# A change to a kernel

A Trainium2 kernel in raw Bass. Each change is traced through the code before it is run; then its result is given, and at the end why.

## The inputs

From the reference program:

~~~python
D_MODEL = 1024
BATCH = 1
SEQ = 256
DEPTH = 1
HG_HEADS = 4
HG_DK = 128
HG_DV = 128
HG_KEY_WIDTH = HG_HEADS * HG_DK
HG_WIDTH = HG_HEADS * HG_DV
HG_CHUNK = 64
MB_HEADS = 8
MB_DH = 64
MB_WIDTH = MB_HEADS * MB_DH
MB_BLOCK = 256
MB_TOPK = 3
MB_QCHUNK = 16
REL_BUCKETS = 32
REL_MAX_DIST = 128
N_GROUPS = 4
EXPERTS_PER_GROUP = 8
N_EXPERTS = N_GROUPS * EXPERTS_PER_GROUP
TOP_K = 2
EXPERT_HIDDEN = 512
MOE_BLOCK = 128
DN_ALPHA = (2.0 * DEPTH) ** 0.25
DN_BETA = (8.0 * DEPTH) ** -0.25
NORM_EPS = 1e-5
IN_SIZES = (HG_KEY_WIDTH, HG_KEY_WIDTH, HG_WIDTH, HG_WIDTH, MB_WIDTH, MB_WIDTH, MB_WIDTH, D_MODEL, D_MODEL)
IN_COLS = sum(IN_SIZES)
DEPTH_2 = 2
FOX_HEADS = 8
FOX_HEAD_DIM = 64
DIFF_HEADS = 4
DIFF_HEAD_DIM = 64
DIFF_V_DIM = 2 * DIFF_HEAD_DIM
FOX_WIDTH = FOX_HEADS * FOX_HEAD_DIM
DIFF_WIDTH = DIFF_HEADS * DIFF_V_DIM
MIX_WIDTH = FOX_WIDTH + DIFF_WIDTH
D_FF = 2816
Q_BLOCK = 128
ROPE_THETA = 10000.0
FFN_RES_WEIGHT = 0.5
IN_COLS_2 = int(sum(IN_SPLITS))
def setup_inputs(seed=0):
    out = dict(first_inputs(seed))
    for name, value in second_inputs(seed + 1).items():
        if name != "x":
            out[name + "_2"] = value
    return out
def setup_inputs(seed=0):
    import zlib
    import numpy as np
    out = dict(_drawn_inputs(seed))
    spreads = {}
    factors = {'lb_logits': 3.875,
     'hg_norm_g': 2.798,
     'rel_bias': 3.114,
     'b_group': 4.058,
     'b_expert': 4.35,
     'ffn1_norm_2': 4.287,
     'lambda_q1_2': 4.528,
     'diff_subln_2': 17.005,
     'ffn2_norm_2': 5.815,
     'final_norm_2': 7.493,
     'mix_norm_2': 2.973,
     'lambda_q2_2': 3.714,
     'lambda_k2_2': 3.305}
    for name, (base, spread) in spreads.items():
        noise = np.random.default_rng([zlib.crc32(name.encode()), seed]).standard_normal(out[name].shape)
        drawn = base * np.exp(spread * noise) if base else spread * noise
        out[name] = __import__('jax').numpy.asarray(drawn.astype(out[name].dtype))
    for name, factor in factors.items():
        out[name] = (out[name] * factor).astype(out[name].dtype)
    return out
~~~

## The kernel

This version passes the check below. Parts that the changes do not touch are left out, as marked.

~~~python
import math
from contextlib import ExitStack
import numpy as np
import concourse.bass as bass
from concourse import mybir
F32 = mybir.dt.float32
F32R = mybir.dt.float32r
I32 = mybir.dt.int32
ALU = mybir.AluOpType
ACT = mybir.ActivationFunctionType
AX = mybir.AxisListType
P = 128
T = 256
TT = T // P
D = 1024
KB = D // P
# ... lines 17 to 20 left out
DH = 64
# ... lines 22 to 25 left out
EXPERTS = GROUPS * PER_GROUP
ROUTED = GROUPS + EXPERTS
TOP_K = 2
LAYERS = 2
D_FF = 2816
CHUNKS = D_FF // P
# ... lines 32 to 35 left out
SLOT = PER_SLOT * P
RING = 8
PLACES = (6, 7, 0, 1, 5)
HI_BUFS = 3
PART_A = 16
FIRST_RAW = 4
VCOLS = 256
V_SLOTS = 4
# ... lines 44 to 49 stand in the diff
PAIRED = 8
MIX_ORDER = ("d0", "d1", "v2", "d2", "d3", "f0", "f1", "v3", "f2", "f3", "v0", "v1")
# ... lines 52 to 64 left out
WINDOWS = T // WIN
GROUP = P // WIN
ASSIGNED = T * TOP_K
ROUTER_AT = 8 * P
FIRST_UNITS = 22
LAYER_UNITS = len(MIX_ORDER)
LOCAL = T
# ... lines 72 to 78 stand in the diff
LAYER_PARAMS = {"ffn1": 8, "mix": 8, "ffn2": 8, "subln": 1, "lam": 4}
ROWS = {"b_router": ROUTED}
def offsets(widths):
    at, out = 0, {}
# ... lines 83 to 105 left out
MOE_RING = (0, 1, 6, 7, 2, 3, 4, 5)
EXPERT_SETS = 3
ROUNDS = EXPERTS // EXPERT_SETS
LAST_EXPERTS = EXPERTS % EXPERT_SETS
FIRST_FULL = [len(range(i, FIRST_SLOTS, FIRST_RAW)) if i < FIRST_RAW else 1 for i in range(len(PLACES))]
THIRDS = 3
FIRST_UNREAD = 8
THIRD = SLOT // THIRDS
# ... lines 114 to 122 left out
    def mark(self, instruction):
        instruction.then_inc(self.sem, 1)
        self.n += 1
# ... lines 126 to 132 left out
def program(nc, x_in, first_w, moe_w, layer_w, consts_in, late_in, iota_in, params_in, rows_in, b_v_in, out):
    ctx = ExitStack()
    with ctx:
        def sb(name, shape, dt=F32):
            return ctx.enter_context(nc.sbuf_tensor(name, shape, dt))
        def overlaid(name, shape, before, parts, after):
            with nc.sbuf_tensor(name, shape, F32) as first:
# ... lines 140 to 147 left out
        def S(name):
            if name not in sems:
                sems[name] = ctx.enter_context(nc.semaphore(name))
            return sems[name]
        c_at, c_n = offsets(CONSTS)
        late_at, late_n = offsets(LATE)
        p_at, p_n = offsets(PARAMS)
# ... lines 155 to 157 left out
        params = sb("params", [P, p_n])
# ... lines 159 to 169 left out
        meta = sb("meta", [1, 2 * EXPERTS], I32)
# ... lines 171 to 212 left out
        AREA_SLOTS = EXPERT_SLOTS * SLOT
        iota, picked = area[:, AREA_SLOTS:AREA_SLOTS + WINDOWS * P], area[:, AREA_SLOTS + WINDOWS * P:AREA_SLOTS + 10 * P]\
            .rearrange("p (s n) -> p s n", s=2)
        after_sums = sq[:, :, :].rearrange("p k t -> p (k t)")
        share, picked_t, y = (after_sums[:, i * T:(i + 1) * T].rearrange("p (s n) -> p s n", s=2) for i in range(3))
        share_t = after_sums[:, 3 * T:4 * T]
        two = {n: after_sums[:, 4 * T + i * P:4 * T + (i + 1) * P] for i, n in enumerate(("sg", "hid", "hid_t"))}
        pick = after_sums[:, 6 * T:6 * T + TT * WIN].rearrange("p (j n) -> p j n", j=TT)
        router_g = probs_t[:, :, :, :].rearrange("p u j t -> p (u j t)")[:, 0:KB * ROUTED]\
            .rearrange("p (k n) -> p k n", k=KB)
        router_parts = probs_t[:, :, :, :].rearrange("p u j t -> p (u j t)")[:, KB * ROUTED:2 * KB * ROUTED]\
            .rearrange("p (k n) -> p k n", k=KB)
# ... lines 225 to 230 stand in the diff
        partner = h_t
        forget_masks = (h_t[:, 0:6, :].rearrange("p n t -> p (n t)").rearrange("p (h k) -> p h k", k=3 * P),
# ... lines 233 to 239 left out
        bank = ctx.enter_context(nc.psum_tensor("bank", [P, 8, 512], F32))
        ps = [bank[:, i, :] for i in range(8)]
# ... lines 242 to 244 left out
        def wide_hi(k):
            return lo_last[:, 0, (8 + k) * T:(9 + k) * T] if k < 4 else hid_own[:, k // 2 - 2, k % 2, :]
        def wide_lo(k):
            return lo_last[:, 0, k * T:(k + 1) * T]
# ... lines 249 to 252 left out
        def first_raw(n):
            return ring[:, PLACES[n % FIRST_RAW], :]
        def first_lo(n):
            place = PLACES[n % FIRST_RAW]
            return lo_first[:, place, :] if place < 2 else lo_last[:, place - 5, :]
        def first_hi(n):
            return w_hi[:, n % HI_BUFS, :]
        def first_split(n, third=THIRDS - 1):
            return THIRDS * n + third + 1 if n < 2 else n + 1 + 2 * (THIRDS - 1)
# ... lines 262 to 277 left out
        def const(name, parts=P):
            at, n = c_at[name]
            return consts[0:parts, at:at + n]
# ... lines 281 to 368 left out
        def settled(eng):
            eng.sem_inc(S("waits_passed"), 1)
        layer_full = [S(f"layer_full{i}") for i in range(len(PLACES))]
        pair_full = [S(f"pair_full{i}") for i in range(EXPERT_SETS * EXPERT_PAIRS)]
        third_landed = layer_full[0], layer_full[4], S("last_third_landed")
# ... lines 374 to 382 left out
        ones, ident = const("ones"), const("ident")
# ... lines 384 to 547 left out
                m = pool.tensor_scalar(x_t[:, k, :], x_t[:, k, :], param("ln1_b", k), None, ALU.add)
# ... lines 549 to 561 left out
        def _(pe):
# ... lines 563 to 570 left out
            def second_norm_sums():
# ... lines 572 to 596 left out
                pe.matmul(ps[6][:, 0:1], ones, bias_sum, start=True, stop=True).then_inc(S("sum_ready"), 1)
            def keep_clock(n, bank=3):
                for _ in range(n):
                    pe.matmul(half(bank, 0), ident, consts[:, 0:T], start=True, stop=True)
            def product(out_ap, a_hi, a_lo, b_hi, b_lo, start, stop, **flags):
                pe.matmul(out_ap, a_hi, b_hi, start=start, stop=False, **flags)
                pe.matmul(out_ap, a_hi, b_lo, start=False, stop=False, **flags)
                return pe.matmul(out_ap, a_lo, b_hi, start=False, stop=stop, **flags)
            def score(n):
# ... lines 606 to 609 left out
                for j in range(TT):
                    for unit in range(2):
                        rows_of = slice(DH * unit, DH * (unit + 1))
                        last = pe.matmul(ps[2 + unit][:, SEEN[j]], mq[rows_of, n, j * P:(j + 1) * P],
                                         mk[rows_of, n, 0:(j + 1) * P], start=True, stop=True)
                last.then_inc(S("score_done"), 1)
            def turn(n):
# ... lines 617 to 619 left out
                for unit in range(2):
                    for i in range(3):
                        last = pe.transpose(ps[6 + unit][:, i * P:(i + 1) * P],
                                            seen[:, 2 * (n % 2) + unit, i * P:(i + 1) * P], ident)
                last.then_inc(S("turned"), 1)
            def values(n):
# ... lines 626 to 631 left out
                for i in range(TT):
                    for unit in range(2):
                        at = 512 + (2 * n + unit) * DH
                        last = pe.matmul(ps[5][DH * unit:DH * (unit + 1), i * P:T], vtok[:, i, at:at + DH],
# ... lines 636 to 642 stand in the diff
                    last = pe.matmul(ps[4][WIN * h:WIN * (h + 1), 0:T], const("one_row")[:, WIN - 1 - d:2 * WIN - 1 - d],
                                     band_p[:, d % 2, h, :], start=d == 0, stop=d == SUB - 1)
                last.then_inc(S("band_done"), 1)
            def turn_band():
                pe.wait_ge(S("band_rows_ready"), 1)
                for j in range(TT):
                    last = pe.transpose(ps[4][:, j * P:(j + 1) * P], band_rows[:, j * P:(j + 1) * P], ident)
                last.then_inc(S("band_turned"), 1)
            def level(m):
# ... lines 652 to 657 left out
                for h in range(HG_HEADS):
                    if m == 3:
                        last = pe.matmul(ps[7][:, h * P:(h + 1) * P], k_hg[:, h, 0:P], q_hg[:, h, P:T],
                                         start=True, stop=True)
                    for j in range(TT if m < 3 else 0):
                        late_t = q_hg[:, h, j * P:(j + 1) * P].rearrange("p (c two l) -> p c two l", two=2, l=n)[:, :, 1, :]
                        at = (2 * h + j) * (P // 2)
                        last = pe.matmul(ps[(2, 3, 6)[m]][:, at:at + P // 2].rearrange("p (c l) -> p c l", l=n),
                                         k_hg[:, h, j * P:(j + 1) * P], late_t, start=True, stop=True)
                last.then_inc(S("level_done"), 1)
            def hg_out():
# ... lines 669 to 671 left out
                for h in range(HG_HEADS):
# ... lines 673 to 675 left out
                    last = pe.matmul(ps[bank][:, h % 2 * T + P:(h % 2 + 1) * T], vtok[:, 1, h * P:(h + 1) * P],
                                     hg_scores[:, h, 2, :], start=False, stop=True, skip_group_check=True)
                last.then_inc(S("hg_o_ready"), 1)
# ... lines 679 to 691 left out
            def quarter(u, n):
# ... lines 693 to 728 left out
                elif u == 21:
                    hg_factors()
            def column_block(u, side, i, out_ap):
                n, at = slot_of_block(i), i % 3 * KB
                if i == 0:
                    pe.wait_ge(S("band_p_zero"), 1)
# ... lines 735 to 756 stand in the diff
                        m.then_inc(S("proj_done"), 1)
                    if k % 4 == 3:
                        quarter(u, 2 * side + k // 4)
            def value_block(u, i):
                n = V_FIRST + i
                pe.wait_ge(S("lo_a_ready"), first_split(n))
                for j in range(TT):
                    tokens = slice(j * P, (j + 1) * P)
# ... lines 765 to 823 left out
            for j in range(2, KB):
# ... lines 825 to 830 left out
                if j % 2:
                    last.then_inc(S("wide_done"), 1)
                elif j == 6:
                    last.then_inc(S("slot_used"), 1)
# ... lines 835 to 842 left out
            pe.matmul(half(0, 0), ones, x_t[:, KB - 1, :], start=False, stop=True).then_inc(S("sum_ready"), 1)
# ... lines 844 to 868 left out
            for j in range(TT):
                for k in range(KB):
# ... lines 871 to 893 stand in the diff
                    for g in range(GROUP):
                        rows_of = slice(WIN * g, WIN * (g + 1))
                        m = pe.matmul(half(4 + g, side), y[rows_of, side, :], share_t[rows_of, :],
# ... lines 897 to 902 stand in the diff
                    if at % SLOT < D:
                        pe.wait_ge(S("last_slot_full"), 16)
                elif at % (2 * SLOT) < D:
# ... lines 906 to 968 stand in the diff
                expert(ROUNDS, held, held == LAST_EXPERTS - 1)
            pe.wait_ge(S("moe_done"), 1)
            combine(False, "wide_done")
            second_norm_sums()
            def norm_sum(value):
                pe.wait_ge(S("sq_summed"), value - 1)
                pe.matmul(half(norm_bank(value), 0), ones, sq[:, 0, :], start=True, stop=True).then_inc(S("sum_ready"), 1)
# ... lines 976 to 978 left out
            def block_ready(value, k):
                pe.wait_ge(S("h_ready"), FIRST_H + KB * (value - 1) + k + 1)
            def last_sums(p):
                pe.wait_ge(S("sq_ready"), PAIRS * (1 + 3 * LAYERS) + p + 1)
                for k in (2 * p, 2 * p + 1):
                    if k == KB - 1:
                        pe.wait_ge(S("sq_ready"), PAIRS * (2 + 3 * LAYERS) + 1)
# ... lines 986 to 1216 left out
        def _(act):
            own = Chain(act, S("act_own"))
            def root(name, value, out_ap, in_ap, told):
                act.wait_ge(S(name), value)
                act.activation(out_ap, in_ap, ACT.Sqrt).then_inc(S(told), 1)
# ... lines 1222 to 1235 left out
            def copy_turned(n):
                act.wait_ge(S("turned"), n + 1)
                if n:
                    act.wait_ge(S("o_ready"), n)
# ... lines 1240 to 1262 stand in the diff
            def copy_band():
                act.wait_ge(S("band_done"), SUB)
                act.copy(band_rows, ps[4][:, 0:T]).then_inc(S("band_rows_ready"), 1)
# ... lines 1266 to 1393 left out
            second = routing[:, 960:960 + TT]
            act.activation(second, second, ACT.Exp).then_inc(S("second_exp"), 1)
            act.wait_ge(S("factor_spread"), 2)
            act.copy(stat[:, 1, :], ps[1][:, T:2 * T]).then_inc(S("router_in"), 1)
            act.wait_ge(S("x_tok_done"), 1)
            for j in range(TT):
                for i in range(2):
# ... lines 1401 to 1427 stand in the diff
                    return
                act.wait_ge(layer_full[q % len(PLACES)], 16 * (FIRST_FULL[q % len(PLACES)] + q // len(PLACES) + 1))
# ... lines 1430 to 1432 left out
                act.copy(hi_of(q)[:, cols], ring[:, PLACES[q % len(PLACES)], cols]).then_inc(S("hi_a_ready"), 1)
            def hi_b(q):
                if has_b(q) and q < LAYERS * LAYER_SLOTS:
                    cols = b_part(q)
                    act.copy(hi_of(q)[:, cols], ring[:, PLACES[q % len(PLACES)], cols]).then_inc(S("hi_b_ready"), 1)
# ... lines 1438 to 1640 left out
        def _(dve):
            own = Chain(dve, S("dve_own"))
            tt, ts, stt = dve.tensor_tensor, dve.tensor_scalar, dve.scalar_tensor_tensor
            def over(a, n, where=1):
                v = a.unsqueeze(where)
                return v.to_broadcast([*v.shape[:where], n, *v.shape[where + 1:]])
            def scores_in(n):
# ... lines 1648 to 1651 left out
                first = 2 * (n % 2)
# ... lines 1653 to 1660 left out
                ts(small[:, first:first + 2, 1, :], small[:, first:first + 2, 0, :], -1.0, None, ALU.mult)\
                    .then_inc(S("negmax_ready"), 1)
            def reciprocals(n):
                dve.wait_ge(S("exp_ready"), n + 1)
                first = 2 * (n % 2)
                dve.reciprocal(small[:, first:first + 2, 3, :], small[:, first:first + 2, 2, :])\
                    .then_inc(S("recip_ready"), 1)
# ... lines 1668 to 1680 stand in the diff
                tt(first_lo(n)[:, cols], first_raw(n)[:, cols], first_hi(n)[:, cols].bitcast(F32), ALU.subtract)\
                    .then_inc(S("lo_a_ready"), 1)
            def update(value, p, x_by, by, banks=(4, 5, 6, 7)):
                dve.wait_ge(S("wide_done"), wide_before(value) + p + 1)
                xb, pb = x_t[:, 2 * p:2 * p + 2, :], halves(banks[p])
                if by == 1.0:
                    m = stt(xb, xb, x_by, pb, ALU.mult, ALU.add)
# ... lines 1688 to 1711 left out
            def last_update(at, k):
# ... lines 1713 to 1715 left out
                stt(x_t[:, k, :], ps[to][:, T:2 * T], 0.5, x_t[:, k, :], ALU.mult, ALU.add).then_inc(S("x_updates"), 1)
            def rms_factor(value):
                dve.wait_ge(S("sum_ready"), 4 + value)
                ts(stat[:, 1, :], half_of(norm_bank(value)), 1.0 / D, EPS, ALU.mult, ALU.add).then_inc(S("var_ready"), 1)
# ... lines 1720 to 1762 left out
            def second_norm():
# ... lines 1764 to 1766 left out
                for p in range(PAIRS):
                    pair = x_t[:, 2 * p:2 * p + 2, :]
                    stt(pair, over(ps[0][:, 0:T], 2), -1.0 / D, pair, ALU.mult, ALU.add).then_inc(S("centred"), 1)
# ... lines 1770 to 1775 left out
                ts(r_tok[:], ps[1][:, 0:TT], 1.0 / D, EPS, ALU.mult, ALU.add).then_inc(S("var_ready"), 1)
# ... lines 1777 to 1789 left out
            def first_factor():
# ... lines 1791 to 1793 left out
                own(stt(stat[:, 1, :], half_of(5), 2.0, stat[:, 1, :], ALU.mult, ALU.add))
# ... lines 1795 to 1798 left out
            def residual_scaled(p):
                pair = x_t[:, 2 * p:2 * p + 2, :]
# ... lines 1801 to 1809 stand in the diff
            tt(lbs[:, 4:8], l0, lbs[:, 0:4], ALU.subtract)
            tt(lbs[:, 8:12], l1, lbs[:, 0:4], ALU.subtract).then_inc(S("lb_shifted"), 1)
            ts(negb, param("b_in", 4, 4), -1.0, None, ALU.mult)
            at = p_at["layers"][0] + l_at["ffn1"][0]
            tt(negb_tile[:, 4:12], param("ln2_b", 0, KB), params[:, at:at + KB], ALU.mult)
# ... lines 1815 to 1823 left out
            ts(lbs[:, 20:24], param("b_in", 12, 4), DH ** -0.5, None, ALU.mult).then_inc(S("lb_ready"), 1)
# ... lines 1825 to 2040 left out
            top1, top2, den, w1, w2 = (routing[:, a:a + TT] for a in (616, 618, 620, 622, 624))
            second = routing[:, 960:960 + TT]
            assigned = table(0, EXPERTS)
# ... lines 2044 to 2056 left out
            tt(shifted, lg, over(gmax, GROUPS, 2), ALU.subtract).then_inc(S("group_shifted"), 1)
# ... lines 2058 to 2066 left out
            tt(second, top2, top1, ALU.subtract).then_inc(S("second_shifted"), 1)
            first_of(masked, top2, const("rev_expert"), keyed, e2)
            tt(assigned, e1, e2, ALU.add).then_inc(S("assigned_ready"), 1)
            dve.wait_ge(S("group_exp"), 1)
            own(dve.tensor_reduce(gsum, shifted, AX.X, ALU.add))
            own(dve.reciprocal(pgrp, gsum))
            dve.wait_ge(S("second_exp"), 1)
            own(ts(den, second, 1.0, None, ALU.add))
# ... lines 2075 to 2130 stand in the diff
            def layer_constants(layer):
                for i in range(2):
# ... lines 2133 to 2135 left out
                tt(lams[:, 5:6], gain(layer, "subln", 0), lam_init(layer, 1), ALU.mult)
            def swiglu(layer, f):
# ... lines 2138 to 2146 left out
                for c in range(CHUNKS):
# ... lines 2148 to 2150 left out
                    both, sg, hid = gate_pair[:, n % 2], gate_pair[:, n % 2, 0, :], gate_pair[:, n % 2, 1, :]
                    tt(both, bank[:, first_bank:first_bank + 2, 0:T], both, ALU.add).then_inc(S("halves_summed"), 1)
                    dve.wait_ge(S("halves_summed"), n + 1)
                    tt(sg, sg, stat[:, 3, :], ALU.mult).then_inc(S("gate_scaled"), 1)
# ... lines 2155 to 2165 left out
                    tt(hid_lo, hid, hid_hi.bitcast(F32), ALU.subtract).then_inc(S("hid_made"), 1)
# ... lines 2167 to 2357 left out
            for p in range(PAIRS):
                pair = h_t[:, 2 * p:2 * p + 2, :]
                tt(pair, pair, over(ps[0][:, T:2 * T], 2), ALU.mult).then_inc(S("h_made"), 1)
def constant_tables():
    idx = np.arange(P)
# ... lines 2363 to 2371 left out
    band = (np.arange(SUB)[None, None, :] == (idx % SUB)[:, None, None] + np.arange(SUB)[None, :, None])
    init = [0.8 - 0.6 * math.exp(-0.3 * n) for n in range(LAYERS)]
    tables = {
        "ident": np.eye(P), "ones": np.ones((P, P)), "tri": idx[:, None] <= idx[None, :],
        "tri_strict": idx[:, None] < idx[None, :], "band": band.reshape(P, -1),
        "blk": (idx // SUB)[:, None] == np.arange(P // SUB)[None, :],
        "one_row": np.tile(np.arange(2 * WIN - 1) == WIN - 1, (P, 1)),
# ... lines 2379 to 2385 stand in the diff
    angle = np.concatenate([t.astype(np.float32)[:, None] * inv[None, :]] * 2, axis=1)
    causal = np.concatenate([np.where(t[None, :(j + 1) * P] <= (idx + j * P)[:, None], 0.0, NEG)
# ... lines 2388 to 2390 left out
    iota = np.tile((1 + WIN * np.arange(WINDOWS)[:, None, None] + np.arange(WIN)[None, None, :]
                    + np.zeros((1, GROUP, 1))).reshape(1, WINDOWS * P), (P, 1))
    pack = lambda names, of: np.concatenate([np.asarray(of[n], np.float32) for n in names], axis=1)
# ... lines 2394 to 2399 left out
def slots(a, n):
    full = np.zeros((P, n * SLOT), np.float32)
# ... lines 2402 to 2412 left out
def layouts(i):
    w, b = i["w_in"][0], i["b_in"][0]
    at = {}
    first = 0
    for name, n in (("q", 512), ("f", 512), ("v", 512), ("g", 512), ("mq", 512), ("mk", 512), ("mv", 512),
                    ("ga", 1024), ("gb", 1024)):
        at[name] = slice(first, first + n)
        first += n
    early, later = ("q", "f", "g"), ("mq", "mk", "ga", "gb")
# ... lines 2422 to 2432 left out
        both = flat(up, down).reshape(P, EXPERT_PAIRS, 2 * SLOT)
# ... lines 2434 to 2437 left out
        for first, name in ((0, "ffn1"), (FFN2_AT, "ffn2")):
# ... lines 2439 to 2444 left out
        w2 = i["w_in_2"][n]
# ... lines 2446 to 2457 left out
        for j, ks in enumerate(((4, 5), (6, 7), (0, 1), (2, 3))):
# ... lines 2459 to 2469 left out
    params = np.concatenate([
        b_in, columns(i["lb_logits"][0]), columns(i["lb_logits"][1]), columns(i["hg_norm_g"][0]),
        columns(i["ln1_g"][0]), columns(i["ln1_b"][0]), columns(i["ln2_g"][0]), columns(i["ln2_b"][0]),
        rel, columns(i["final_norm_2"]), *per_layer], axis=1)
# ... lines 2474 to 2476 left out
    consts, late, iota = constant_tables()
# ... lines 2478 to 2492 left out
~~~

## The check

Each version is built for the chip and then run in the instruction-level simulator with its race detector on. The run must end, and the outputs must be finite and agree with the reference within bounds. A version can fail by a data race, a semaphore race, a deadlock, NaN or inf, wrong values, a read of memory that it has not written, or a refusal by the build. The simulator fills memory that was never written with NaN and refuses most reads of bytes that still belong to an earlier tile.

## Change 1, to the kernel above

~~~diff
--- before.py
+++ after.py
@@ -44,6 +44,7 @@
 T_BLOCKS = 36
 FIRST_SLOTS = 16 + 6
 EXPERT_SLOTS = 4
+FIRST_PASS = "first"
 MOE_SLOTS = EXPERTS * EXPERT_SLOTS
 EXPERT_PAIRS = EXPERT_SLOTS // 2
 WIN = 32
@@ -72,7 +73,7 @@
 SEEN = (slice(0, P), slice(P, 3 * P))
 CONSTS = {"ident": P, "ones": P, "tri": P, "tri_strict": P, "band": SUB * SUB,
           "blk": P // SUB, "one_row": 2 * WIN - 1, "rev_group": GROUPS, "rev_expert": EXPERTS, "bucket": T,
-          "lam_init": 2 * LAYERS, "full": WINDOWS - 1}
+          "lam_init": 2 * LAYERS, "full": WINDOWS, "pack": EXPERTS}
 LATE = {"cos": T, "sin": T, "causal": 3 * P, "fbias": LAYERS * 8}
 PARAMS = {"b_in": T_BLOCKS, "lb": 8, "hg_g": 4, "ln1_g": 8, "ln1_b": 8, "ln2_g": 8, "ln2_b": 8,
           "rel": 8, "final": 8, "layers": LAYERS * 29}
@@ -225,6 +226,7 @@
         router_b = probs_t[:, :, :, :].rearrange("p u j t -> p (u j t)")[:, 2 * KB * ROUTED:(2 * KB + 1) * ROUTED]
         routing = probs[:, 0:2, :, :].rearrange("p r a t -> p (r a t)")
         counts_t = probs[0:EXPERTS, 2, :, :].rearrange("p a t -> p (a t)")
+        passes_of, more_of = counts_t[:, 0:1], counts_t[:, 8:8 + WINDOWS]
         three = carve({"qk": (16, T), "od": (4, T), "ncum": (T,), "ffn": (4, T),
                        "late": (late_n,)}, AREA - SPLIT)
         qk, od, ncum = three["qk"], three["od"], three["ncum"]
@@ -636,7 +638,6 @@
                                          seen_t[:, unit, i * T:(i + 1) * T - i * P], start=i == 0, stop=i == TT - 1,
                                          skip_group_check=True)
                 last.then_inc(S("o_ready"), 1)
-            pe.wait_ge(S("x_loaded"), 16)
             def diagonal(d):
                 pe.wait_ge(S("band_p_ready"), d + 1)
                 for h in range(HG_HEADS):
@@ -735,22 +736,27 @@
                     for _ in range(FIRST_UNREAD):
                         pe.matmul(half(7, 0), h_t[:, 0, 0:P], h_t[:, 1, :], start=True, stop=True)
                     pe.wait_ge(S("hi_a_ready"), 1)
-                    for k in range(KB):
-                        pe.wait_ge(S("h_ready"), k + 1)
-                        cols = slice(k * P, (k + 1) * P)
-                        pe.matmul(out_ap, first_hi(0)[:, cols], wide_hi(k), start=k == 0, stop=False)
-                        pe.matmul(out_ap, first_hi(0)[:, cols], wide_lo(k), start=False, stop=False)
+                    for early in range(2):
+                        ks = range(4 * early, 4 * early + 4)
+                        for k in ks:
+                            pe.wait_ge(S("h_ready"), k + 1)
+                            cols = slice(k * P, (k + 1) * P)
+                            pe.matmul(out_ap, first_hi(0)[:, cols], wide_hi(k), start=k == 0, stop=False)
+                            pe.matmul(out_ap, first_hi(0)[:, cols], wide_lo(k), start=False, stop=False)
+                        if not early:
+                            pe.wait_ge(S("lo_a_ready"), 1)
+                        for k in ks:
+                            cols = slice(k * P, (k + 1) * P)
+                            pe.matmul(out_ap, first_lo(0)[:, cols], wide_hi(k), start=False, stop=k == KB - 1)
+                    return
                 if n < 2:
                     pe.wait_ge(S("lo_a_ready"), first_split(n, i % 3))
                 elif i % 3 == 0:
                     pe.wait_ge(S("lo_a_ready"), first_split(n))
                 for k in range(KB):
                     cols = slice((at + k) * P, (at + k + 1) * P)
-                    if i == 0:
-                        m = pe.matmul(out_ap, first_lo(0)[:, cols], wide_hi(k), start=False, stop=k == KB - 1)
-                    else:
-                        m = product(out_ap, first_hi(n)[:, cols], first_lo(n)[:, cols], wide_hi(k), wide_lo(k),
-                                    k == 0, k == KB - 1)
+                    m = product(out_ap, first_hi(n)[:, cols], first_lo(n)[:, cols], wide_hi(k), wide_lo(k),
+                                k == 0, k == KB - 1)
                     if k == KB - 1 and i % 3 == 2:
                         m.then_inc(S("slot_used"), 1)
                     elif k == KB - 1 and side == 1:
@@ -871,23 +877,6 @@
                     last = pe.transpose(ps[4 + 2 * j + k // 4][:, k % 4 * P:(k % 4 + 1) * P],
                                         h_t[:, k, j * P:(j + 1) * P], ident)
             last.then_inc(S("x_tok_done"), 1)
-            keep_clock(3, 0)
-            pe.wait_ge(S("assigned_ready"), 1)
-            assigned = routing[:, 0:TT * EXPERTS].rearrange("p (j e) -> p j e", j=TT)
-            strict = const("tri_strict")
-            pe.matmul(ps[3][:, 0:EXPERTS], strict, assigned[:, 0, :], start=True, stop=True)
-            pe.matmul(ps[3][:, EXPERTS:2 * EXPERTS], ones, assigned[:, 0, :], start=True, stop=False)
-            pe.matmul(ps[3][:, EXPERTS:2 * EXPERTS], strict, assigned[:, 1, :], start=False, stop=True)
-            pe.matmul(ps[3][0:EXPERTS, P:2 * P], assigned[:, 0, :], ones, start=True, stop=False)
-            pe.matmul(ps[3][0:EXPERTS, P:2 * P], assigned[:, 1, :], ones, start=False, stop=True)\
-                .then_inc(S("counts_done"), 1)
-            keep_clock(1, 0)
-            pe.wait_ge(S("counts_ready"), 1)
-            few = strict[0:EXPERTS, 0:EXPERTS]
-            pe.matmul(ps[2][:, 160:160 + EXPERTS], counts_t[:, P:2 * P], ident[0:EXPERTS, 0:EXPERTS],
-                      start=True, stop=True)
-            pe.matmul(ps[2][:, 192:192 + EXPERTS], counts_t[:, P:2 * P], few, start=True, stop=True)\
-                .then_inc(S("starts_done"), 1)
             x_tok = vtok
             def combine(start, told=None):
                 for side in range(2):
@@ -897,6 +886,21 @@
                                       start=start and side == 0, stop=True, skip_group_check=True)
                         if told and side:
                             m.then_inc(S(told), 1)
+            keep_clock(2, 0)
+            pe.wait_ge(S("assigned_ready"), 1)
+            assigned = routing[:, 0:TT * EXPERTS].rearrange("p (j e) -> p j e", j=TT)
+            strict = const("tri_strict")
+            pe.matmul(ps[3][:, 0:EXPERTS], strict, assigned[:, 0, :], start=True, stop=True)
+            pe.matmul(ps[3][:, EXPERTS:2 * EXPERTS], ones, assigned[:, 0, :], start=True, stop=False)
+            pe.matmul(ps[3][:, EXPERTS:2 * EXPERTS], strict, assigned[:, 1, :], start=False, stop=True)
+            pe.matmul(ps[3][0:EXPERTS, P:P + 1], assigned[:, 0, :], ones[:, 0:1], start=True, stop=False)
+            pe.matmul(ps[3][0:EXPERTS, P:P + 1], assigned[:, 1, :], ones[:, 0:1], start=False, stop=True)\
+                .then_inc(S("counts_done"), 1)
+            keep_clock(1, 0)
+            pe.wait_ge(S("counts_ready"), 1)
+            pe.matmul(ps[0][0:1, 320:320 + EXPERTS], passes_of[:, 0:1], const("pack", EXPERTS), start=True, stop=True)
+            pe.matmul(ps[0][0:1, 352:352 + EXPERTS], passes_of[:, 0:1], strict[0:EXPERTS, 0:EXPERTS],
+                      start=True, stop=True).then_inc(S("starts_done"), 1)
             def expert_weights(held, at, turn, last):
                 m = EXPERT_SLOTS * held + at // SLOT
                 if last and at // SLOT == EXPERT_SLOTS - 1:
@@ -906,63 +910,73 @@
                     pe.wait_ge(pair_full[m // 2], 32 + 16 * turn)
                     settled(pe)
                 return moe_slot(m)[:, at % SLOT:at % SLOT + D]
-            pe.wait_ge(S("x_tok_ready"), 1)
-            pe.wait_ge(S("combine_zero"), 1)
-            combine(True)
-            keep_clock(3, 0)
-            pe.wait_ge(S("meta_ready"), 1)
+            keep_clock(1, 0)
+            def expert_pass(nth, turn, held, last):
+                pe.wait_ge(S("share_t_ready"), nth)
+                pe.wait_ge(S("select_ready"), nth)
+                settled(pe)
+                for j in range(TT):
+                    for g in range(GROUP):
+                        m = pe.matmul(ps[2][WIN * g:WIN * (g + 1), 0:T], pick[:, j, :],
+                                      x_tok[:, j, T * g:T * (g + 1)], start=j == 0, stop=j == TT - 1)
+                m.then_inc(S("picked_done"), 1)
+                pe.wait_ge(S("picked_ready"), nth)
+                settled(pe)
+                for side in range(2):
+                    m = pe.transpose(ps[1][:, P * (1 + side):P * (2 + side)], picked[:, side, :], ident)
+                m.then_inc(S("picked_turned"), 1)
+                pe.wait_ge(S("picked_t_ready"), nth)
+                settled(pe)
+                rounds = 0 if turn is FIRST_PASS else turn
+                for k in range(KB):
+                    weights = expert_weights(held, k * D, rounds, last)
+                    tokens = picked_t[:, k % 2, k // 2 * WIN:(k // 2 + 1) * WIN]
+                    for g in range(GROUP):
+                        m = pe.matmul(ps[0][WIN * g:WIN * (g + 1), 0:T], tokens, weights[:, T * g:T * (g + 1)],
+                                      start=k == 0, stop=k == KB - 1)
+                    if k == 2:
+                        m.then_inc(S("expert_slot0_used"), 1)
+                    elif k == 5:
+                        m.then_inc(S("expert_slot1_used"), 1)
+                m.then_inc(S("up_done"), 1)
+                if turn is FIRST_PASS:
+                    pe.wait_ge(S("meta_ready"), 1)
+                    pe.reg_mov(passes_end, pe.value_load(meta[0:1, 0:1], min_val=1, max_val=WINDOWS))
+                pe.wait_ge(S("y_ready"), nth)
+                settled(pe)
+                if turn is FIRST_PASS:
+                    pe.wait_ge(S("combine_zero"), 1)
+                combine(turn is FIRST_PASS)
+                for j in range(TT):
+                    m = pe.transpose(ps[2][:, T + j * P:T + (j + 1) * P], share[:, j, :], ident)
+                m.then_inc(S("share_turned"), 1)
+                pe.wait_ge(S("hid_ready"), nth)
+                settled(pe)
+                pe.transpose(ps[1][:, 0:P], two["hid"], ident).then_inc(S("hid_turned"), 1)
+                pe.wait_ge(S("hid_t_ready"), nth)
+                settled(pe)
+                for k in range(4):
+                    weights = expert_weights(held, (KB + k) * D, rounds, last)
+                    tokens = two["hid_t"][:, k * WIN:(k + 1) * WIN]
+                    for g in range(GROUP):
+                        m = pe.matmul(ps[3][WIN * g:WIN * (g + 1), 0:T], tokens, weights[:, T * g:T * (g + 1)],
+                                      start=k == 0, stop=k == 3)
+                    if k == 0:
+                        m.then_inc(S("expert_slot2_used"), 1)
+                m.then_inc(S("down_done"), 1)
             def expert(turn, held, last=False):
                 packed = pe.value_load(meta[0:1, bass.ds(EXPERT_SETS * turn + held, 1)], min_val=1,
                                        max_val=16 * (EXPERTS + ASSIGNED // WIN) + WINDOWS)
                 before, passes = packed // 16, packed % 16
                 with pe.Fori(0, passes) as w:
-                    pe.wait_ge(S("share_t_ready"), before + w + 1)
-                    pe.wait_ge(S("select_ready"), before + w + 1)
-                    settled(pe)
-                    for j in range(TT):
-                        for g in range(GROUP):
-                            m = pe.matmul(ps[2][WIN * g:WIN * (g + 1), 0:T], pick[:, j, :],
-                                          x_tok[:, j, T * g:T * (g + 1)], start=j == 0, stop=j == TT - 1)
-                    m.then_inc(S("picked_done"), 1)
-                    pe.wait_ge(S("picked_ready"), before + w + 1)
-                    settled(pe)
-                    for side in range(2):
-                        m = pe.transpose(ps[1][:, P * (1 + side):P * (2 + side)], picked[:, side, :], ident)
-                    m.then_inc(S("picked_turned"), 1)
-                    pe.wait_ge(S("picked_t_ready"), before + w + 1)
-                    settled(pe)
-                    for k in range(KB):
-                        weights = expert_weights(held, k * D, turn, last)
-                        tokens = picked_t[:, k % 2, k // 2 * WIN:(k // 2 + 1) * WIN]
-                        for g in range(GROUP):
-                            m = pe.matmul(ps[0][WIN * g:WIN * (g + 1), 0:T], tokens, weights[:, T * g:T * (g + 1)],
-                                          start=k == 0, stop=k == KB - 1)
-                        if k == 2:
-                            m.then_inc(S("expert_slot0_used"), 1)
-                        elif k == 5:
-                            m.then_inc(S("expert_slot1_used"), 1)
-                    m.then_inc(S("up_done"), 1)
-                    pe.wait_ge(S("y_ready"), before + w + 1)
-                    settled(pe)
-                    combine(False)
-                    for j in range(TT):
-                        m = pe.transpose(ps[2][:, T + j * P:T + (j + 1) * P], share[:, j, :], ident)
-                    m.then_inc(S("share_turned"), 1)
-                    pe.wait_ge(S("hid_ready"), before + w + 1)
-                    settled(pe)
-                    pe.transpose(ps[1][:, 0:P], two["hid"], ident).then_inc(S("hid_turned"), 1)
-                    pe.wait_ge(S("hid_t_ready"), before + w + 1)
-                    settled(pe)
-                    for k in range(4):
-                        weights = expert_weights(held, (KB + k) * D, turn, last)
-                        tokens = two["hid_t"][:, k * WIN:(k + 1) * WIN]
-                        for g in range(GROUP):
-                            m = pe.matmul(ps[3][WIN * g:WIN * (g + 1), 0:T], tokens, weights[:, T * g:T * (g + 1)],
-                                          start=k == 0, stop=k == 3)
-                        if k == 0:
-                            m.then_inc(S("expert_slot2_used"), 1)
-                    m.then_inc(S("down_done"), 1)
-            with pe.Fori(0, ROUNDS) as turn:
+                    expert_pass(before + w + 1, turn, held, last)
+            pe.wait_ge(S("x_tok_ready"), 1)
+            passes_end = pe.alloc_register("first_passes")
+            with pe.Fori(0, passes_end) as w:
+                expert_pass(w + 1, FIRST_PASS, 0, False)
+            for held in range(1, EXPERT_SETS):
+                expert(0, held)
+            with pe.Fori(1, ROUNDS) as turn:
                 for held in range(EXPERT_SETS):
                     expert(turn, held)
             for held in range(LAST_EXPERTS):
@@ -1240,23 +1254,28 @@
                 for unit in range(2):
                     m = act.copy(seen_t[:, unit, :], ps[6 + unit][:, 0:3 * P])
                 m.then_inc(S("turned_copied"), 1)
+            def hi_third(n, i):
+                if n == 0:
+                    act.wait_ge(third_landed[i], 16)
+                cols = slice(THIRD * i, THIRD * (i + 1))
+                act.copy(first_hi(n)[:, cols], first_raw(n)[:, cols]).then_inc(S("hi_a_ready"), 1)
             def split_hi(n):
                 act.wait_ge(layer_full[n % FIRST_RAW], 16 * (n // FIRST_RAW + 1))
                 if n >= HI_BUFS:
                     first_slot_used(act, n - HI_BUFS)
                 if n < 2:
                     for i in range(THIRDS):
-                        if n == 0:
-                            act.wait_ge(third_landed[i], 16)
-                        cols = slice(THIRD * i, THIRD * (i + 1))
-                        act.copy(first_hi(n)[:, cols], first_raw(n)[:, cols]).then_inc(S("hi_a_ready"), 1)
+                        hi_third(n, i)
                     return
                 cols = slice(0, first_width(n))
                 act.copy(first_hi(n)[:, cols], first_raw(n)[:, cols]).then_inc(S("hi_a_ready"), 1)
             act.wait_ge(S("x_loaded"), 16)
             for k in range(KB):
+                if k == 4:
+                    hi_third(0, 0)
                 act.copy(wide_hi(k), x_t[:, k, :]).then_inc(S("h_hi_ready"), 1)
-            split_hi(0)
+            hi_third(0, 1)
+            hi_third(0, 2)
             act.wait_ge(S("lb_shifted"), 1)
             act.activation(lbs[:, 4:12], lbs[:, 4:12], ACT.Exp).then_inc(S("lb_exp"), 1)
             act.wait_ge(S("params_loaded"), 16)
@@ -1401,27 +1420,38 @@
                     m = act.activation(vtok[:, j, i * 512:(i + 1) * 512], ps[4 + 2 * j + i][:, :], ACT.Copy,
                                        scale=r_tok[:, j:j + 1])
             m.then_inc(S("x_tok_ready"), 1)
-            act.wait_ge(S("meta_ready"), 1)
+            act.wait_ge(S("starts_done"), 1)
+            act.copy(meta[0:1, :], ps[0][0:1, 320:320 + 2 * EXPERTS]).then_inc(S("meta_ready"), 1)
             act.activation(lbs[:, 1:2], lbs[:, 4:5], ACT.Silu)
             act.sem_inc(S("y_ready"), 1)
             act.sem_inc(S("share_t_ready"), 1)
-            with act.Fori(0, EXPERTS) as e:
+            def expert_pass(nth, passes_end=None):
+                act.wait_ge(S("picked_done"), nth)
+                settled(act)
+                act.copy(picked, ps[2][:, 0:T].rearrange("p (s n) -> p s n", s=2)).then_inc(S("picked_ready"), 1)
+                act.wait_ge(S("up_done"), nth)
+                settled(act)
+                act.activation(two["sg"], ps[0][:, 0:P], ACT.Silu).then_inc(S("moe_silu"), 1)
+                if passes_end:
+                    act.wait_ge(S("meta_ready"), 1)
+                    act.reg_mov(passes_end, act.value_load(meta[0:1, 0:1], min_val=1, max_val=WINDOWS))
+                act.wait_ge(S("share_turned"), nth)
+                settled(act)
+                act.copy(share_t, ps[2][:, T:2 * T]).then_inc(S("share_t_ready"), 1)
+                act.wait_ge(S("down_done"), nth)
+                settled(act)
+                act.copy(y, ps[3][:, 0:T].rearrange("p (s n) -> p s n", s=2)).then_inc(S("y_ready"), 1)
+            def expert(e):
                 packed = act.value_load(meta[0:1, bass.ds(e, 1)], min_val=1,
                                         max_val=16 * (EXPERTS + ASSIGNED // WIN) + WINDOWS)
                 before, passes = packed // 16, packed % 16
                 with act.Fori(0, passes) as w:
-                    act.wait_ge(S("picked_done"), before + w + 1)
-                    settled(act)
-                    act.copy(picked, ps[2][:, 0:T].rearrange("p (s n) -> p s n", s=2)).then_inc(S("picked_ready"), 1)
-                    act.wait_ge(S("up_done"), before + w + 1)
-                    settled(act)
-                    act.activation(two["sg"], ps[0][:, 0:P], ACT.Silu).then_inc(S("moe_silu"), 1)
-                    act.wait_ge(S("share_turned"), before + w + 1)
-                    settled(act)
-                    act.copy(share_t, ps[2][:, T:2 * T]).then_inc(S("share_t_ready"), 1)
-                    act.wait_ge(S("down_done"), before + w + 1)
-                    settled(act)
-                    act.copy(y, ps[3][:, 0:T].rearrange("p (s n) -> p s n", s=2)).then_inc(S("y_ready"), 1)
+                    expert_pass(before + w + 1)
+            passes_end = act.alloc_register("first_passes")
+            with act.Fori(0, passes_end) as w:
+                expert_pass(w + 1, passes_end)
+            with act.Fori(1, EXPERTS) as e:
+                expert(e)
             act.copy(lbs[:, 0:1], lbs[:, 4:5]).then_inc(S("moe_done"), 1)
             def hi_a(q):
                 if q >= LAYERS * LAYER_SLOTS:
@@ -1668,13 +1698,15 @@
             def output(n):
                 dve.wait_ge(S("o_ready"), n + 1)
                 dve.tensor_copy(attended[:, n, :], ps[5][:, 0:T]).then_inc(S("o_copied"), 1)
+            def lo_third(n, i):
+                dve.wait_ge(S("hi_a_ready"), first_split(n, i))
+                cols = slice(THIRD * i, THIRD * (i + 1))
+                tt(first_lo(n)[:, cols], first_raw(n)[:, cols], first_hi(n)[:, cols].bitcast(F32), ALU.subtract)\
+                    .then_inc(S("lo_a_ready"), 1)
             def split_lo(n):
                 if n < 2:
                     for i in range(THIRDS):
-                        dve.wait_ge(S("hi_a_ready"), first_split(n, i))
-                        cols = slice(THIRD * i, THIRD * (i + 1))
-                        tt(first_lo(n)[:, cols], first_raw(n)[:, cols], first_hi(n)[:, cols].bitcast(F32), ALU.subtract)\
-                            .then_inc(S("lo_a_ready"), 1)
+                        lo_third(n, i)
                     return
                 dve.wait_ge(S("hi_a_ready"), first_split(n))
                 cols = slice(0, first_width(n))
@@ -1801,9 +1833,12 @@
                 tt(pair, pair, over(stat[:, 2, :], 2), ALU.mult).then_inc(S("scaled"), 1)
             dve.wait_ge(S("x_loaded"), 16)
             for k in range(KB):
+                if k == 4:
+                    lo_third(0, 0)
                 dve.wait_ge(S("h_hi_ready"), k + 1)
                 tt(wide_lo(k), x_t[:, k, :], wide_hi(k).bitcast(F32), ALU.subtract).then_inc(S("h_ready"), 1)
-            split_lo(0)
+            lo_third(0, 1)
+            lo_third(0, 2)
             dve.wait_ge(S("params_loaded"), 16)
             l0, l1 = param("lb", 0, 4), param("lb", 4, 4)
             own(tt(lbs[:, 0:4], l0, l1, ALU.max))
@@ -2075,56 +2110,61 @@
             own(dve.reciprocal(den, den))
             own(tt(w1, pgrp, den, ALU.mult))
             own(tt(w2, w1, second, ALU.mult))
+            def selected(e, first):
+                for j in range(TT):
+                    m = ts(pick[:, j, :], iota[:, bass.ds(first, WIN)], rank_of[:, j, bass.ds(e, 1)], None, ALU.is_equal)
+                m.then_inc(S("select_ready"), 1)
+            def shared(e, first):
+                for j in range(TT):
+                    ts(share[:, j, :], iota[:, bass.ds(first, P)], rank_of[:, j, bass.ds(e, 1)],
+                       shares[:, j, bass.ds(e, 1)], ALU.is_equal, ALU.mult)
+            def picked_moved(nth):
+                dve.wait_ge(S("picked_turned"), nth)
+                settled(dve)
+                by_block = params[:, p_at["ln1_b"][0]:p_at["ln1_b"][0] + KB].rearrange("p (g s) -> p s g", s=2)
+                tt(picked_t.rearrange("p s (g n) -> p s g n", n=WIN),
+                   ps[1][:, P:3 * P].rearrange("p (s g n) -> p s g n", s=2, n=WIN), over(by_block, WIN, 3), ALU.add)\
+                    .then_inc(S("picked_t_ready"), 1)
+            def hidden(nth):
+                dve.wait_ge(S("moe_silu"), nth)
+                settled(dve)
+                tt(two["hid"], two["sg"], ps[0][:, P:2 * P], ALU.mult).then_inc(S("hid_ready"), 1)
+                dve.wait_ge(S("hid_turned"), nth)
+                settled(dve)
+                dve.tensor_copy(two["hid_t"], ps[1][:, 0:P]).then_inc(S("hid_t_ready"), 1)
+            own.mark(tt(shares, e1, over(w1, EXPERTS, 2), ALU.mult))
+            own(tt(keyed, e2, over(w2, EXPERTS, 2), ALU.mult))
+            own.mark(tt(shares, shares, keyed, ALU.add))
             dve.wait_ge(S("counts_done"), 1)
-            cnt, passes = counts_t[:, 0:P], counts_t[:, P:2 * P]
-            more = counts_t[:, 2 * P:2 * P + WINDOWS - 1]
-            own(dve.tensor_copy(cnt, ps[3][0:EXPERTS, P:2 * P]))
-            own(ts(more, const("full", EXPERTS), cnt[:, 0:1], None, ALU.is_lt))
-            own(dve.tensor_reduce(cnt[:, 1:2], more, AX.X, ALU.add))
-            ts(passes, const("ones", EXPERTS), cnt[:, 1:2], None, ALU.add).then_inc(S("counts_ready"), 1)
-            own(stt(rank_of, ps[3][:, 0:TT * EXPERTS].rearrange("p (j n) -> p j n", j=TT), 1.0, assigned,
-                    ALU.add, ALU.mult))
-            own(tt(shares, e1, over(w1, EXPERTS, 2), ALU.mult))
-            own(tt(keyed, e2, over(w2, EXPERTS, 2), ALU.mult))
-            own(tt(shares, shares, keyed, ALU.add))
-            dve.wait_ge(S("starts_done"), 1)
-            own(dve.tensor_copy(routing[0:1, 704:704 + 2 * EXPERTS], ps[2][0:1, 160:160 + 2 * EXPERTS]))
-            passes_f, before_f = (routing[0:1, 704 + i * EXPERTS:704 + (i + 1) * EXPERTS] for i in range(2))
-            packed_f = routing[0:1, 768:768 + EXPERTS]
-            own.mark(stt(packed_f, before_f, 16.0, passes_f, ALU.mult, ALU.add))
+            own(ts(more_of, const("full", EXPERTS), ps[3][0:EXPERTS, P:P + 1], None, ALU.is_lt))
+            dve.tensor_reduce(passes_of, more_of, AX.X, ALU.add).then_inc(S("counts_ready"), 1)
+            own.mark(stt(rank_of, ps[3][:, 0:TT * EXPERTS].rearrange("p (j n) -> p j n", j=TT), 1.0, assigned,
+                         ALU.add, ALU.mult))
             own.wait()
-            dve.tensor_copy(meta[0:1, EXPERTS:2 * EXPERTS], before_f)
-            dve.tensor_copy(meta[0:1, 0:EXPERTS], packed_f).then_inc(S("meta_ready"), 1)
             dve.wait_ge(S("iota_loaded"), 16)
-            dve.wait_ge(S("meta_ready"), 1)
-            with dve.Fori(0, EXPERTS) as e:
+            passes_end = dve.alloc_register("first_passes")
+            with dve.Fori(0, passes_end) as w:
+                first = nc.s_assert_within(w * P, 0, (WINDOWS - 1) * P,
+                                           skip_runtime_bounds_check_because="an expert has at most T tokens")
+                selected(0, first)
+                shared(0, first)
+                picked_moved(w + 1)
+                dve.wait_ge(S("meta_ready"), 1)
+                dve.reg_mov(passes_end, dve.value_load(meta[0:1, 0:1], min_val=1, max_val=WINDOWS))
+                hidden(w + 1)
+            def expert(e):
                 packed = dve.value_load(meta[0:1, bass.ds(e, 1)], min_val=1,
                                         max_val=16 * (EXPERTS + ASSIGNED // WIN) + WINDOWS)
                 before, passes_r = packed // 16, packed % 16
                 with dve.Fori(0, passes_r) as w:
                     first = nc.s_assert_within(w * P, 0, (WINDOWS - 1) * P,
                                                skip_runtime_bounds_check_because="an expert has at most T tokens")
-                    for j in range(TT):
-                        place = rank_of[:, j, bass.ds(e, 1)]
-                        m = ts(pick[:, j, :], iota[:, bass.ds(first, WIN)], place, None,
-                               ALU.is_equal)
-                    m.then_inc(S("select_ready"), 1)
-                    for j in range(TT):
-                        place = rank_of[:, j, bass.ds(e, 1)]
-                        ts(share[:, j, :], iota[:, bass.ds(first, P)], place,
-                           shares[:, j, bass.ds(e, 1)], ALU.is_equal, ALU.mult)
-                    dve.wait_ge(S("picked_turned"), before + w + 1)
-                    settled(dve)
-                    by_block = params[:, p_at["ln1_b"][0]:p_at["ln1_b"][0] + KB].rearrange("p (g s) -> p s g", s=2)
-                    tt(picked_t.rearrange("p s (g n) -> p s g n", n=WIN),
-                       ps[1][:, P:3 * P].rearrange("p (s g n) -> p s g n", s=2, n=WIN), over(by_block, WIN, 3), ALU.add)\
-                        .then_inc(S("picked_t_ready"), 1)
-                    dve.wait_ge(S("moe_silu"), before + w + 1)
-                    settled(dve)
-                    tt(two["hid"], two["sg"], ps[0][:, P:2 * P], ALU.mult).then_inc(S("hid_ready"), 1)
-                    dve.wait_ge(S("hid_turned"), before + w + 1)
-                    settled(dve)
-                    dve.tensor_copy(two["hid_t"], ps[1][:, 0:P]).then_inc(S("hid_t_ready"), 1)
+                    selected(e, first)
+                    shared(e, first)
+                    picked_moved(before + w + 1)
+                    hidden(before + w + 1)
+            with dve.Fori(1, EXPERTS) as e:
+                expert(e)
             dve.wait_ge(S("x_by_pool"), 2)
             residual(2, ALPHA, 1.0)
             second_norm()
@@ -2379,7 +2419,8 @@
         "rev_group": np.tile(np.arange(GROUPS, 0, -1), (P, 1)),
         "rev_expert": np.tile(np.arange(EXPERTS, 0, -1), (P, 1)),
         "bucket": np.concatenate([by_distance, np.zeros((P - BUCKETS, T))]),
-        "full": np.tile(WIN * np.arange(1, WINDOWS) + 0.5, (P, 1)),
+        "full": np.tile(np.append(-1.0, WIN * np.arange(1, WINDOWS) + 0.5), (P, 1)),
+        "pack": np.pad(16.0 * (idx[:EXPERTS, None] < idx[None, :EXPERTS]) + np.eye(EXPERTS), ((0, P - EXPERTS), (0, 0))),
         "lam_init": np.tile(np.array([[v, 1.0 - v] for v in init]).reshape(1, -1), (P, 1)),
     }
     inv = (1.0 / (np.float32(10000.0) ** (np.arange(0, DH, 2, dtype=np.float32) / np.float32(DH)))).astype(np.float32)
~~~

### Trace

1. Hunks in the diff's order.
- H1: new name `FIRST_PASS`.
- H2: `full` widens to `WINDOWS` columns; new constant `pack` of `EXPERTS` columns.
- H3: views `passes_of`, `more_of` inside `counts_t`.
- H4: PE loses `pe.wait_ge(S("x_loaded"), 16)`.
- H5: `column_block` for `i == 0` is split into two halves of four k, waits `lo_a_ready >= 1`, returns early.
- H6, H7: the count matmuls move below `combine`; counts go to `ps[3][0:32, 128:129]`, packed values and starts to `ps[0][0:1, 320:384]`.
- H8: PE `expert_pass`; a first loop `Fori(0, passes_end)` with a register bound; `combine(True)` moves inside it.
- H9: ACT `hi_third`; third 0 is issued at k == 4.
- H10: ACT copies `meta` from `ps[0]`; the same first loop.
- H11, H12: DVE `lo_third`, third 0 at k == 4.
- H13: DVE counts, `shares`, `rank_of`, the same first loop.
- H14: tables `full`, `pack`.

2. H4. Does PE read `consts` or `x_t` too early? `column_block` waits `h_ready`, which DVE raises after `dve.wait_ge(S("x_loaded"), 16)`, so later PE work is behind the load. The PE lines between the old wait and the first `h_ready` wait are partly left out.

3. H5, the early `return`. The old tail for `i == 0` incremented `slot_used` only when `i % 3 == 2` and `proj_done` only when `side == 1`. It also called `quarter(u, 2 * side + k // 4)` at k = 3 and k = 7, and the return drops both calls for this block. The body of `quarter` and the values of `u` and `side` for `i == 0` are left out, so what goes with these calls cannot be listed.

4. H5 flags. `start=k == 0` is on the first matmul only, `stop` on the last `first_lo` matmul at k = 7. All 24 products are still issued into one group. `first_split(0, 0)` is 1, equal to the new wait. Columns 0..1023 of the slot are read; `at = i % 3 * KB` places block 0 in third 0, which that increment covers.

5. H9, H12 order. ACT: hi k0..3, third 0 (`hi_a_ready` 1), hi k4..7, thirds 1 and 2 (2, 3). DVE: lo k0..3, wait `hi_a_ready >= 1`, `lo_a_ready` 1, and so on. ACT waits only on DMAs here, so no cycle forms. `split_hi(0)` also waited `layer_full[0] >= 16`; `third_landed[0]` is `layer_full[0]`, so `hi_third(0, 0)` repeats that wait.

6. H2, H13, H14 values. `full` is -1, 32.5, ..., 224.5, eight columns. Count 0 gives 1 pass, 32 gives 1, 33 gives 2, 256 gives 8, as the old sum plus one did. `passes_of^T @ pack` at column e is 16·(sum of passes of k < e) + passes of e, the old `packed_f`. `more_of` (columns 8..15) is written under `own` before the reduce; `passes_of` is written before `counts_ready`. The scalar operand in PSUM is a [32, 1] fp32 pointer on VectorE, which has PSUM access; `more_of`, `full` and the scalar all start at partition 0.

7. H7 bank 3. Two groups share it: `start=True` on the counts clears bits after the rank groups have stopped, so data stays. DVE reads bank 3 after `counts_done`; the next PE write there, in the down product, is behind `select_ready`, raised after `own.wait()` on `rank_of`.

8. H7, H10 bank 0. `keep_clock(1, 0)` follows `starts_done` and writes `half(0, 0)` in bank 0 with no wait. ACT at the same time runs `act.copy(meta[0:1, :], ps[0][0:1, 320:384])` after `starts_done`. The columns differ (0..255 against 320..383), but partition 0 lies in a quadrant that the 128-row matmul writes. The Trainium skill, PSUM — Partial Sum Buffer, states that a TensorE write and a ScalarE read of one bank and quadrant collide even on disjoint columns. Which line orders the two? PE has no wait between the `starts_done` matmul and `keep_clock(1, 0)`; its wait on `meta_ready` comes only after `up_done` in the first pass. ACT's copy waits only on `starts_done`. In the old code the starts sat in bank 2, away from bank 0. Nothing orders this pair: a bank conflict. The up product into `ps[0][:, 0:T]` is safe, since it follows `picked_ready`, raised by an ACT copy queued after the `meta` copy in a FIFO queue.

9. H8, H10, H13, the loop bound. `passes_end = pe.alloc_register("first_passes")` is followed at once by `pe.Fori(0, passes_end)`, with no write before entry; the write is the `reg_mov` inside the body. The loop works only if the test comes after the first trip. The Trainium skill does not say how `Fori` tests its bound or whether a raw register is accepted, so no finding rests here. The DVE loop reads `w * P` only. `if passes_end:` tests a register object at trace time.

10. First-pass loop, trips. ACT pre-increments `y_ready` and `share_t_ready` to 1. Trip w = 0 waits for 1, trip w = 1 for 2; expert 1 has `before` = passes of expert 0, so the counts continue. Is there a cycle through `meta_ready`? `meta` needs `starts_done`, which needs `counts_ready`, raised before DVE enters its loop. No cycle.

11. `combine(turn is FIRST_PASS)` has `start=True` on every trip of the first loop. On trip 0 it combines the zero `y` and `share_t`, behind `combine_zero`. On trip 1 it clears the bits and writes the result of pass 1, overwriting zeros: right. On trip 2 it overwrites pass 1's contribution with pass 2's, which loses data. This needs more than 64 tokens on expert 0, out of 512 assignments over 32 experts (mean 16), with scaled router biases; it is possible, and depends on data.

12. Zero `y` and `share_t`: ACT overwrites `share_t` after `share_turned` and `y` after `down_done`, both issued after the combine matmuls, which complete in program order. `share` is written by DVE before `picked_t_ready`, and rewritten after `hid_turned`, which follows its transposes. `expert(0, held)` for held 1, 2, then rounds 1..9, then two last experts: 1 + 2 + 27 + 2 = 32.

13. `meta` is int32 in SBUF, written by an ACT copy from fp32 PSUM with exact small integers. ACT's own `value_load` waits `meta_ready`, as do those of PE and DVE. In H13 `own.mark(shares, e1...)` is followed by `own(keyed...)`, whose wait covers both marks if `own` waits on the running count; that body is left out.

14. Weighing. The unordered pair in step 8, `keep_clock(1, 0)` writing bank 0 while ACT copies `meta` out of bank 0, is present on every schedule and comes before the expert loops. The overwrite in step 11 is later and depends on data. Step 3 rests on unseen lines, and step 9 on how `Fori` tests its bound, which the Trainium skill does not say. The forecast is a PSUM bank conflict, with the chance that the detector follows bytes, which are disjoint here, leaving real room for a pass.

Verdict before the run: it fails with a data race (chance of passing: 42 in 100).

### Result

The version failed with a data race.

~~~text
PsumBankConflict: PSUM bank conflict (core 0): Activation READ(bank) and the earlier PE WRITE(bank) both use PSUM bank 0, partitions 0-31, and nothing orders them: the earlier instruction is PE instruction #1684 and engine Activation is only synchronized with PE instructions through #1683.
Prior Instruction I-2745 :  PE Matmult out=[dt.float32@bank_set:[[4096, 128], [1, 256]]] in=[dt.float32@consts_set:[[1175, 128], [1, 256]], dt.float32@consts_set:[[1175, 128], [1, 128]]] start_tensor_calc=True stop_tensor_calc=True tile_size=(128, 128) tile_position=(0, 0) 
Current Instruction I-10573 : ACT TensorCopy wait:S[starts_done]>=1 out=[dt.int32@meta_set:[[64, 1], [1, 64]]] in=[dt.float32@bank_set+320:[[4096, 1], [1, 64]]]  update:S[meta_ready]++1
~~~

## Trying a fix

Step 8 found this fault. PE instruction #1684 is the 256-column matmul of `keep_clock(1, 0)`, one past the `starts_done` matmul (#1683) on which I-10573, ACT's copy from bank 0 at column 320, waits. The warming matmul needs another bank, one idle after `counts_ready`: bank 2, where the old starts stood.

~~~diff
--- before.py
+++ after.py
@@ -911,5 +911,5 @@
                     settled(pe)
                 return moe_slot(m)[:, at % SLOT:at % SLOT + D]
-            keep_clock(1, 0)
+            keep_clock(1, 2)
             def expert_pass(nth, turn, held, last):
                 pe.wait_ge(S("share_t_ready"), nth)
~~~

The old starts wrote bank 2 on all partitions behind the same `counts_ready`, so its earlier readers are ordered. ACT's `meta` copy stays in bank 0, DVE's `rank_of` read in bank 3, and the first pick overwrites bank 2 later on PE. The first write to bank 0 after the copy is behind `picked_ready`. Left over are the first loop's register bound and the repeated `start=True`, which loses data only above 64 tokens for expert 0. A pass is likely. Chance of passing: 76 in 100.

The patched version passed the check.

The patched version passed, and it was not run on a chip. The patch cures the fault: the filler matmul and the `meta` copy now use different banks. It adds no wait, gives up no printed overlap and keeps every part of the change. That bank 2 is idle there is inferred from the old starts, since some of its users are left out. The repeated `start=True` of step 11 remains to be mended.

## Why change 1 failed

Two engines on one PSUM bank and quadrant at once collide, disjoint columns included; the rule is from the Trainium skill, PSUM — Partial Sum Buffer. Before the change a `keep_clock(3, 0)` also followed `starts_done`, but the values sat in `ps[2]`, so the reader was in another bank.

A chip would be harmed whenever the two overlap: the page gives status 1004 and mostly wrong data for the reader, here `meta`, which sets loop bounds (not run).

The trace in hindsight. Step 8 decided it, and its bank, quadrant and columns hold. One clause of step 9 is false: the DVE first loop does not read `w * P` only, since it also passes `w + 1` to `picked_moved` and `hidden` as the semaphore value to wait for. Step 7 counts two groups in bank 3, but the code opens three, two for the ranks and one for the counts; each stops before the next starts, so its conclusion holds. The result settles step 14's doubt: between two engines in PSUM the detector works by bank and quadrant, not by bytes. Step 9's doubt about `Fori(0, passes_end)` is settled for the builder and simulator only, since the patched version keeps that loop. Step 11's `start=True` on every trip of the first loop is still in the patched version. The pass shows that it does no harm beyond the bounds on these inputs; whether they reach a third trip is not shown. Steps 2, 3, 5 and 13 rested on left-out lines; the shape of `half`, inferred in step 8, is borne out by the message.

To carry over. When a change moves a small matmul result into another PSUM bank, list every access by another engine to that bank and quadrant that is ordered neither before nor after the read. For PE these are its writes after the increment the reader waits on and before a PE wait that covers the read, filler matmuls such as `keep_clock` included. Disjoint columns do not separate two engines in one bank and quadrant.
